# A change to a kernel

A Trainium2 kernel in raw Bass. Each change is traced through the code before it is run; then its result is given, and at the end why.

## The inputs

From the reference program:

~~~python
D_MODEL = 1024
BATCH = 1
SEQ = 256
DEPTH = 2
CTX_LEN = 256
GRID_W = 64
MLA_H = 6
Q_RANK = 256
KV_RANK = 128
NOPE_D = 64
ROPE_D = 32
V_D = 64
QK_D = NOPE_D + ROPE_D
ROPE_BASE = 10000.0
ML_H = 4
ML_D = 96
ML_W = ML_H * ML_D
ML_CONV = 3
ML_CHUNK = 64
NA_H = 4
NA_D = 64
NA_W = NA_H * NA_D
WIN_R = 8
WIN_C = 16
MLA_W = MLA_H * V_D
D_MIX = MLA_W + ML_W + NA_W
SPLIT_SIZES = (Q_RANK, KV_RANK, ROPE_D, ML_W, ML_W, 4 * ML_H, NA_W, NA_W, NA_W)
N_IN = Q_RANK + KV_RANK + ROPE_D + 2 * ML_W + 4 * ML_H + 3 * NA_W
N_EXPERTS = 16
N_GROUPS = 4
EXPERTS_PER_GROUP = N_EXPERTS // N_GROUPS
TOP_K = 2
D_FF_EXPERT = 256
Q_BLOCK = 128
EPS = 1e-6
kernel_name = "hybrid_mla_mlstm_natten_moe_dit"
~~~

The reference program's inputs, by name, type and shape:

~~~text
x: float32 [1, 256, 1024]
c: float32 [1, 1024]
ctx: float32 [1, 256, 1024]
c_ctx: float32 [1024]
w_mod: float32 [2, 1024, 6144]
b_mod: float32 [2, 6144]
norm1_g: float32 [2, 1024]
norm2_g: float32 [2, 1024]
w_in: float32 [2, 1024, 1968]
w_out: float32 [2, 1024, 1024]
mla_qnorm_g: float32 [2, 256]
mla_w_uq: float32 [2, 256, 576]
mla_kvnorm_g: float32 [2, 128]
mla_w_ukv: float32 [2, 128, 768]
mla_q_g: float32 [2, 96]
mla_k_g: float32 [2, 96]
ml_conv_w: float32 [2, 3, 384]
ml_conv_b: float32 [2, 384]
ml_w_q: float32 [2, 4, 96, 96]
ml_w_k: float32 [2, 4, 96, 96]
ml_w_v: float32 [2, 4, 96, 96]
ml_gate_b: float32 [2, 16]
ml_norm_g: float32 [2, 384]
ml_skip: float32 [2, 384]
na_q_g: float32 [2, 64]
na_k_g: float32 [2, 64]
na_rpb: float32 [2, 4, 15, 31]
router_w: float32 [1024, 16]
router_b: float32 [16]
moe_w1: float32 [2, 16, 1024, 256]
moe_w3: float32 [2, 16, 1024, 256]
moe_w2: float32 [2, 16, 256, 1024]
~~~

## The kernel

This version passes the check below. Parts that the changes do not touch are left out, as marked.

~~~python
from contextlib import ExitStack
import numpy as np
import concourse.bass as bass
from concourse import mybir
F32 = mybir.dt.float32
U32 = mybir.dt.uint32
ALU = mybir.AluOpType
ACT = mybir.ActivationFunctionType
AX = mybir.AxisListType
P = 128
D = 1024
KD = D // P
DEPTH = 2
L = 256
T = 4
TOK = T * P
EPS = 1e-6
Q_RANK, KV_RANK, ROPE_D, NOPE_D, V_D = 256, 128, 32, 64, 64
QK_D = NOPE_D + ROPE_D
# ... lines 20 to 25 stand in the diff
WIN_R, WIN_C = 8, 16
# ... lines 27 to 30 left out
OFF_Z = OFF_U + ML_W
# ... lines 32 to 59 left out
def rounds(l):
    if l < DEPTH - 1:
        return [(e,) for e in range(N_E)]
    return [(e, e + N_E // 2) for e in range(N_E // 2)]
# ... lines 64 to 71 left out
    at = [(jj, tt) for jj in range(T) for tt in tiles_q(l) if allowed(d, tt, jj)]
# ... lines 73 to 93 left out
def weight_pieces():
    out = []
    out += [("modk", 0, i) for i in range(MOD_FIRST)]
# ... lines 97 to 103 stand in the diff
    return [("mod", l, i) for i in range(MOD_FIRST, MODS)] + [("mod", l + 1, i) for i in range(MOD_FIRST)
# ... lines 105 to 111 left out
def spread(steps, fill):
    out, done = [], 0
# ... lines 114 to 139 left out
def make_schedule():
    s = []
    for l in range(DEPTH):
        tq = tiles_q(l)
        sq = sorted({t // 2 for t in tq})
        if l == 0:
# ... lines 146 to 148 left out
            for i in range(1, MOD_FIRST):
# ... lines 150 to 164 stand in the diff
        s += [("mgrid", l, 0, 0), ("mgrid", l, 0, 1), ("mst", l, 0), ("mmul", l, 0, 0)]
        for h in range(ML_H):
# ... lines 167 to 169 left out
            s += [late[h], ("mev", l, h, 0)] + ([("mhn", l, h - 1)] if h else [])
# ... lines 171 to 173 left out
            s += [("mev", l, h, 1), ("mln", l, h), turn(late[h])]
        late = late[ML_H:]
        n = MLN_MODS[l]
# ... lines 177 to 183 stand in the diff
            prep += ([("cT", l, t)] if now else []) + ([("uqn", l, t - 1)] if last else [])
            prep += ([("uqk", l, t)] if now else []) + ([("qkT", l, t - 1)] if last else [])
            prep += [("uqs", l, t)] if now else []
        late = late[n:]
        fill = [[p] + ([turn(late[i - 1])] if i else []) for i, p in enumerate(late)]
# ... lines 189 to 229 left out
def build(nc, a):
# ... lines 231 to 234 left out
    home, before, last_in = [], [], {}
# ... lines 236 to 248 left out
    def add(key, piece=None):
# ... lines 250 to 252 left out
    for st in schedule:
# ... lines 254 to 272 left out
        elif k in ("gT", "cols", "iota"):
# ... lines 274 to 302 left out
        elif k in ("S", "ET"):
# ... lines 304 to 306 left out
        elif k == "gbc":
            add(st + (0,))
# ... lines 309 to 315 stand in the diff
        elif k == "xT":
# ... lines 317 to 340 left out
    with ctx:
        def sb(name, cols, parts=P):
            return ctx.enter_context(nc.sbuf_tensor(name, [parts, cols], F32))
        def sem(name):
            return ctx.enter_context(nc.semaphore(name))
        bank = [ctx.enter_context(nc.psum_tensor(f"bank{i}", [P, 512], F32)) for i in range(8)]
        def view(reg, off, *shape, parts=P):
            n = int(np.prod(shape))
            ap = reg[0:parts, off:off + n]
            if len(shape) == 2:
                return ap.rearrange("p (a b) -> p a b", a=shape[0])
            if len(shape) == 3:
                return ap.rearrange("p (a b c) -> p a b c", a=shape[0], b=shape[1])
            return ap
        X = sb("X", T * D)
        Xv = view(X, 0, T, D)
        WORK = sb("WORK", 4096)
        XS = view(WORK, 0, T, D)
        H = sb("H", 4608)
# ... lines 360 to 375 stand in the diff
        QTM = [view(M, 1536 + 576 * i, MLA_H, QK_D) for i in (0, 1)]
        KTM = [view(M, 2688 + 576 * i, MLA_H, QK_D) for i in (0, 1)]
        QT = view(M, 3840, MLA_H, TOK, parts=QK_D)
        KT = view(M, 6912, MLA_H, TOK, parts=QK_D)
        VV = PRv[:, :, 0:MLA_H * V_D].rearrange("p t (h e) -> p t h e", h=MLA_H)
        XG = [view(M, 1024 * i, D) for i in (0, 1, 2)]
# ... lines 382 to 385 left out
        TABS = view(M, 3520, N_E, 4)
# ... lines 387 to 399 left out
        NKT = view(N_R, 1024, 2, TOK)
        BIAS = view(N_R, 2048, 2, NA_H, L)
        RINGW = sb("RINGW", SLOTS * 4096)
        W2R = sb("W2R", 2 * 2048)
# ... lines 404 to 418 left out
        COLS = sb("COLS", 3 * P)
# ... lines 420 to 433 left out
        BC = sb("BC", 2 * 352 + 16)
        GEMC = sb("GEMC", 4 * T * ML_H)
        GC = view(GEMC, 0, 4, T, ML_H)
        ST = sb("ST", 256)
        PAD = sb("PAD", 128, 56)
        RWT = sb("RWT", KD * N_E)
        RW = view(RWT, 0, KD, N_E)
        GATE = sb("GATE", T * N_E)
        GATEv = view(GATE, 0, T, N_E)
        RT = sb("RT", 448)
        LASTC = sb("LASTC", 16)
# ... lines 445 to 447 left out
        PAIRU = IDX[:, 2 * T + N_E:2 * T + 2 * N_E]
# ... lines 449 to 455 stand in the diff
        bc_nk = lambda l: BC[:, 352 * l + 256:352 * l + 320]
# ... lines 457 to 463 left out
        pairs = nc.dram_tensor("pairs", [2 * TOK, D], F32, kind="Internal").ap()
# ... lines 465 to 468 left out
        w2_loaded = [sem(f"w2_loaded_{i}") for i in range(6)]
        pack_loaded = sem("pack_loaded")
        params_loaded = sem("params_loaded")
        small_loaded = sem("small_loaded")
        x_loaded = sem("x_loaded")
        pad_loaded = sem("pad_loaded")
        rows_stored = sem("rows_stored")
# ... lines 476 to 496 left out
        uc_ready = sem("uc_ready")
# ... lines 498 to 501 left out
        hn_ready = sem("hn_ready")
# ... lines 503 to 521 left out
        mlt_ready = sem("mlt_ready")
# ... lines 523 to 539 left out
        def bank_of(key):
            return bank[job_at[key] % RING]
        def full_of(key):
            n = job_at[key]
            return full[n % RING], n // RING + 1
        def free_of(key):
            n = job_at[key]
            return free[n % RING], n // RING + 1
        def slot(p):
            h = home[piece_at[p]]
            return WORK[:, :] if h == SLOTS else M[:, 0:4096] if h > SLOTS else RINGW[:, 4096 * h:4096 * (h + 1)]
# ... lines 551 to 572 left out
        norm_n, mv_n, conv_n, mqk_n = order("norm"), order("mv"), order("conv"), order("mqk")
# ... lines 574 to 612 left out
            return ST[:, 240 + 4 * (h % 2):244 + 4 * (h % 2)]
# ... lines 614 to 620 stand in the diff
        def exps(u):
# ... lines 622 to 638 left out
        def rstd_width(s):
# ... lines 640 to 642 left out
                return len(tiles_q(s[1]))
            if s[0] == "cnorm":
                return 2
            return 12 if s[0] == "uqk" else 8
# ... lines 647 to 655 stand in the diff
        W2B = [W2R[:, 0:2048], W2R[:, 2048:4096], PR[:, 0:2048], PR[:, 2048:4096], N_R[:, 2048:4096], X[:, 0:2048]]
        w2_home, w2_user, used, user = {}, {}, [0] * 6, [None] * 6
        for l in range(DEPTH):
            for n, e in enumerate(e for es in rounds(l) for e in es):
# ... lines 660 to 665 left out
        def _(sp):
            def load_mod(p, done):
                c = 512 * p[2]
                sp.dma_start(slot(p).rearrange("p (k n) -> p k n", k=KD),
                             a["w_mod"][p[1]].rearrange("(k p) n -> p k n", p=P)[:, :, c:c + 512]).then_inc(done, 16)
# ... lines 671 to 674 left out
            def dense_weights(l):
# ... lines 676 to 678 left out
                with sp.If(over > 0):
                    sp.wait_ge(*full_of(("y", l, len(rounds(l)) - 1, 1)))
                    with sp.Fori(0, N_E) as e:
                        sp.wait_ge(dn[l]["acc"], e * nt + 1)
                        w13 = RINGW[:, 0:4096].rearrange("p (k n) -> p k n", k=KD)
                        w2 = RINGW[:, 4096:6144].rearrange("p (k n) -> p k n", k=2)
# ... lines 685 to 689 left out
                        sp.dma_start(w2, a["moe_w2"][l][e].rearrange("(k p) n -> p k n", p=P)).then_inc(
# ... lines 691 to 700 left out
            for i, p in enumerate(pieces):
                if p[0] == "w_u" and p[1]:
                    dense_weights(p[1] - 1)
                if p[0] == "w_z":
                    if p[1]:
                        for e in (N_E - 2, N_E - 1):
# ... lines 707 to 713 stand in the diff
                if i == 0:
# ... lines 715 to 732 left out
                dst, k, l = slot(p), p[0], p[1]
                done = slot_loaded[home[i]]
                w_in = a["w_in"][l].rearrange("(k p) n -> p k n", p=P)
                if k == "modk":
                    sp.dma_start(dst.rearrange("p (k n) -> p k n", k=2),
                                 a["w_mod"][l].rearrange("(k p) n -> p k n", p=P)[:, 2 * p[2]:2 * p[2] + 2, 0:4 * 512]
                                 ).then_inc(done, 16)
                elif k == "mod":
                    load_mod(p, done)
                elif k in ("w_u", "w_z", "w_A", "w_B", "w_C"):
# ... lines 743 to 757 stand in the diff
                        done, 16)
                    sp.dma_start(dst[:, KD * FF:2 * KD * FF],
                                 a["moe_w3"][l, e].rearrange("(p k) f -> p (k f)", p=P)).then_inc(done, 16)
                    for e in w2_after(l, e) if p != ("w13", DEPTH - 1, 0) else []:
                        if w2_user[(l, e)] and w2_user[(l, e)][0] == l:
                            sp.wait_ge(*full_of(last_job_of_piece[("w2",) + w2_user[(l, e)]]))
# ... lines 764 to 777 left out
        def _(pool):
            step = [0]
            def link(ins):
                step[0] += 1
                ins.then_inc(pool_step, 1)
                pool.wait_ge(pool_step, step[0])
# ... lines 784 to 791 left out
            for l in range(DEPTH):
                for dst, name in ((bc_qg(l), "mla_q_g"), (bc_kg(l), "mla_k_g"), (bc_nq(l), "na_q_g"),
                                  (bc_nk(l), "na_k_g"), (bc_gb(l), "ml_gate_b")):
                    pool.dma_start(dst, a[name][l].partition_broadcast(P)).then_inc(params_loaded, 16)
# ... lines 796 to 836 left out
            for s in schedule:
# ... lines 838 to 841 left out
                    pool.tensor_tensor(r[:, 0:w], m[:, 0:w], POOL_HALF[:, 0:w], ALU.pow).then_inc(rstd_ready, 1)
                k, l = s[0], layer_of(s)
                if k == "gates":
                    if l == 0:
                        prepare_dram()
                    if l:
                        pool.wait_ge(nmax_ready, max(UNIT_AT[u] for u in UNITS if u[1] == l - 1) + 1)
                    load_bias(l)
                elif k == "mgrid":
                    _, _, h, d = s
                    sign = 1 if d == 0 else -1
                    for i, t in enumerate(tiles_q(l)[::2]):
# ... lines 854 to 891 left out
        def _(act):
            step = [0]
            def link(ins):
                step[0] += 1
                ins.then_inc(act_step, 1)
                act.wait_ge(act_step, step[0])
# ... lines 898 to 901 left out
            def pack(r0, r1, c, n, src):
                act.dma_start(PACK[r0:r1, c:c + n], src).then_inc(pack_loaded, 16)
            for l in range(DEPTH):
                r = 64 * l
                pack(r, r + 48, 0, P, a["b_mod"][l].rearrange("(r p) -> r p", p=P))
                pack(r + 48, r + 56, 0, P, a["norm1_g"][l].rearrange("(r p) -> r p", p=P))
                pack(r + 56, r + 64, 0, P, a["norm2_g"][l].rearrange("(r p) -> r p", p=P))
                pack(16 + 3 * l, 18 + 3 * l, P, P, a["mla_qnorm_g"][l].rearrange("(r p) -> r p", p=P))
# ... lines 910 to 917 stand in the diff
                k, l = s[0], layer_of(s)
                if k == "mod":
# ... lines 920 to 923 left out
                    act.activation(MROW[n % 2], bank_of(s)[:, :], ACT.Copy).then_inc(free_of(s)[0], 1)
# ... lines 925 to 934 left out
                elif k == "hT" and s[4] % 2:
# ... lines 936 to 938 left out
                    for i in (0, 1):
                        kk = 2 * kp + i
                        ins = act.activation(HT[:, kk, st * L:(st + 1) * L], bank_of(s)[:, i * L:(i + 1) * L],
                                             ACT.Identity, scale=AMv[l][:, w - 1, kk, st:st + 1],
                                             bias=MODv[l][:, 24 * (w - 1) + kk, st:st + 1])
# ... lines 944 to 950 stand in the diff
                    act.activation(PRv[:, s[3], c:c + n], bank_of(s)[:, 0:n], ACT.Copy).then_inc(free_of(s)[0], 1)
# ... lines 952 to 958 stand in the diff
                    fa = GEM[:, 0:2, :]
                    link(act.activation(fa, fa, ACT.Exp, scale=-1.0))
                    act.activation(fa, fa, ACT.Ln, bias=1.0).then_inc(lf_ready, 1)
                    act.wait_ge(em_in, l + 1)
                    act.activation(GEM[:, 2:4, :], GEM[:, 2:4, :], ACT.Exp, scale=-1.0).then_inc(em_ready, 1)
                elif k == "mv" and s[2] % 2:
                    act.wait_ge(*full_of(s))
                    act.activation(MV[:, s[2], :, 0:ML_D],
                                   bank_of(s)[:, 0:ML_W].rearrange("p (h e) -> p h e", h=ML_H),
                                   ACT.Copy).then_inc(free_of(s)[0], 1)
                elif k == "conv":
                    act.wait_ge(conv_acc, conv_n[s])
                    act.activation(conv_tmp(s), UC[:, s[2], :], ACT.Tanh).then_inc(conv_tanh, 1)
                elif k == "mqk":
# ... lines 973 to 976 left out
                    act.activation(MK[:, s[2], :], bank_of(key)[0:ML_D, :], ACT.Copy,
                                   scale=ML_D ** -0.5).then_inc(free_of(key)[0], 1)
                elif k == "mgrid":
                    _, _, h, d = s
                    mu = bank_of(s)
# ... lines 982 to 988 stand in the diff
                            ins = act.activation(grid(l, h, d, j, t0, t1), mu[:, t0 * P:t1 * P], ACT.Exp,
# ... lines 990 to 1005 left out
                elif k == "cnorm":
                    t = s[2]
                    m = ssq_cols(s)
                    act.wait_ge(*free_of(("pP", l, "A", t)))
# ... lines 1010 to 1018 left out
                elif k == "uqk":
# ... lines 1020 to 1024 left out
                    if isq:
                        for i in (0, 1):
                            key = s + ("q", i)
                            act.wait_ge(*full_of(key))
                            act.activation(QTM[t % 2][:, 3 * i:3 * i + 3, :],
                                           bank_of(key)[:, 0:288].rearrange("p (h e) -> p h e", h=3),
                                           ACT.Copy).then_inc(free_of(key)[0], 1)
# ... lines 1032 to 1038 left out
                    act.activation(VV[:, t, 3:6, :], kvv[:, :, NOPE_D:], ACT.Copy).then_inc(free_of(key)[0], 1)
# ... lines 1040 to 1047 left out
                elif k == "nT":
# ... lines 1049 to 1053 left out
                    act.activation(NKT[:, :, t * P:(t + 1) * P], bk[:, 2:4, :], ACT.Copy).then_inc(free_of(s)[0], 1)
                elif k == "qkT":
                    for key in qkT_jobs(s):
                        if key[3] == "k":
                            act.wait_ge(*full_of(key))
                            hh = 3 * key[4]
                            act.activation(KT[:, hh:hh + 3, s[2] * P:(s[2] + 1) * P],
                                           bank_of(key)[0:QK_D, 0:384].rearrange("p (h t) -> p h t", h=3),
                                           ACT.Copy).then_inc(free_of(key)[0], 1)
                elif k == "S":
# ... lines 1064 to 1068 left out
                        act.wait_ge(pv_done, pv_at[("mpv", l, ML_H - 1, 1)])
# ... lines 1070 to 1076 stand in the diff
                    u = UNIT_AT[s[1:]]
# ... lines 1078 to 1082 left out
                    act.activation(turned(u)[:, 0:nkt, :].rearrange("p a b -> p (a b)"),
                                   bank_of(s)[:, 0:nkt * P], ACT.Copy).then_inc(free_of(s)[0], 1)
                elif k == "router":
                    act.wait_ge(*full_of(s))
                    act.activation(RROW[:, 0:L], bank_of(s)[0:N_E, 0:L], ACT.Tanh, scale=0.5).then_inc(
                        free_of(s)[0], 1)
                elif k == "gbc":
                    for i in (0, 1):
                        act.wait_ge(*full_of(s + (i,)))
                        act.activation(GB[:, s[3], 512 * i:512 * i + 512], bank_of(s + (i,))[:, :],
                                       ACT.Copy).then_inc(free_of(s + (i,))[0], 1)
                elif k == "gbc2":
                    act.wait_ge(resid_ready, resid_at[("wo", l, tiles_q(l)[-1])])
                    for st in sorted({t // 2 for t in tiles_q(l)}):
                        for i in (0, 1):
                            key = s + (st, i)
                            act.wait_ge(*full_of(key))
                            act.activation(GB[:, st, 512 * i:512 * i + 512], bank_of(key)[:, :],
                                           ACT.Copy).then_inc(free_of(key)[0], 1)
                elif k == "h2T":
                    _, _, t, n = s
                    act.wait_ge(*full_of(s))
                    act.activation(h2_row(l, t).rearrange("p (k j) -> p j k", k=KD)[:, 64 * n:64 * n + 64, :],
                                   bank_of(s)[:, :].rearrange("p (j k) -> p j k", k=KD), ACT.Copy).then_inc(
# ... lines 1107 to 1111 left out
                elif k == "xT":
# ... lines 1113 to 1116 left out
                    act.activation(XGT[n % 2][:, 4:8, :].rearrange("p k t -> p (k t)"), bank_of(s + (1,))[:, :],
                                   ACT.Copy).then_inc(free_of(s + (1,))[0], 1)
                elif k == "ab":
# ... lines 1120 to 1123 left out
                    act.activation(TH[n % 2], bank_of(s)[:, 0:FF], ACT.Tanh, scale=0.5).then_inc(moe_tanh, 1)
                elif k == "yT":
# ... lines 1126 to 1130 left out
                    act.activation(HIDT[n % 2].rearrange("p k t -> p (k t)"), bank_of(key)[:, 0:FF],
                                   ACT.Copy).then_inc(free_of(key)[0], 1)
                elif k == "y":
# ... lines 1134 to 1138 left out
                    if s[2] < DIRECT:
                        act.wait_ge(index_ready, l + 1)
                        act.activation(YO[n % 2][:, 512:1024], bank_of(key)[:, :], ACT.Copy,
                                       scale=TABS[:, s[2], 1:2]).then_inc(free_of(key)[0], 1)
                    else:
                        act.activation(YO[n % 2][:, 512:1024], bank_of(key)[:, :], ACT.Copy).then_inc(
# ... lines 1145 to 1155 left out
                elif k == "dense":
                    nt = len(tiles_q(l))
                    over = act.value_load(OVER[0:1, :])
                    with act.If(over > 0):
                        with act.Fori(0, N_E) as e:
                            for i in range(nt):
                                act.wait_ge(dn[l]["ab"], e * nt + (i + 1))
                                act.activation(TH[0], bank[0][:, 0:FF], ACT.Tanh, scale=0.5).then_inc(
# ... lines 1164 to 1166 left out
        def _(pe):
# ... lines 1168 to 1171 left out
            def flip(out, in_):
                k = in_.shape[0]
                return pe.transpose(out, in_, IDENT[0:k, 0:k])
# ... lines 1175 to 1181 left out
            flip(bank[7][:, 0:16], CIN[0:16, :]).then_inc(cond_full, 1)
            pe.wait_ge(csilu_ready, 2)
            for s in schedule:
                k, l = s[0], layer_of(s)
                tq = tiles_q(l)
                c0 = 0 if l < DEPTH - 1 else L
# ... lines 1188 to 1226 left out
                elif k == "hT":
# ... lines 1228 to 1230 left out
                    for i in (0, 1):
                        for tt in (0, 1):
                            kk = 2 * kp + i
# ... lines 1234 to 1236 left out
                elif k in ("pu", "pz"):
# ... lines 1238 to 1240 left out
                    if k == "pu" and s[2] == 0:
                        for st in (0, 1):
                            for kp in range(4):
                                pe.wait_ge(*free_of(("hT", l, 1, st, kp)))
# ... lines 1245 to 1251 stand in the diff
                    _, _, w, t = s
# ... lines 1253 to 1255 left out
                    wv = slot(("w_" + w, l))[:, 0:KD * n].rearrange("p (k n) -> p k n", k=KD)
# ... lines 1257 to 1269 left out
                elif k == "cols":
                    open_bank(s)
                    pe.wait_ge(rows_ready, l + 1)
                    for q in range(4):
                        for t in range(T):
                            o = (q * T + t) * ML_H
                            ins = flip(bank_of(s)[:, o:o + ML_H], GEM[:, q, t * P:(t + 1) * P])
                    ins.then_inc(full_of(s)[0], 1)
                elif k == "mv":
                    t = s[2]
# ... lines 1280 to 1302 stand in the diff
                    pe.wait_ge(*free_of(("mqk", l, h, "k")))
                    for j in range(T):
                        q0 = c0 if j < 2 else L
# ... lines 1306 to 1319 left out
                elif k == "mpv":
# ... lines 1321 to 1327 left out
                    for t in tq:
                        js = [j for j in range(T) if allowed(d, t, j)]
                        for j in js:
                            ins = pe.matmul(acc[:, t * 97:t * 97 + 97], grid(l, h, d, j, t, t + 1),
# ... lines 1332 to 1342 stand in the diff
                    open_bank(s)
                    pe.wait_ge(cn_ready, cn_n[("cnorm", l, t)])
                    for c in range(0 if t in tq else 2, 3):
                        ins = flip(bank_of(s)[:, c * P:(c + 1) * P], PRv[:, t, c * P:(c + 1) * P])
# ... lines 1347 to 1373 left out
                elif k == "nT":
                    t = s[2]
                    open_bank(s)
                    pe.wait_ge(na_ready, nan_n[("nan", l, t)])
# ... lines 1378 to 1380 left out
                elif k == "S":
# ... lines 1382 to 1384 left out
                    if h == 0 and t == tq[0]:
                        for tt in range(T):
# ... lines 1387 to 1389 left out
                            else:
                                pe.wait_ge(*free_of(("nT", l, tt)))
                    if b == 0:
                        q, kk = QT[:, h, t * P:(t + 1) * P], KT[:, h, 0:nk]
                    else:
                        r = (h % 2) * NA_D
                        q = NQT[r:r + NA_D, h // 2, t * P:(t + 1) * P]
                        kk = NKT[r:r + NA_D, h // 2, 0:nk]
                    pe.matmul(bank_of(s)[:, 0:nk], q, kk, start=True, stop=True).then_inc(full_of(s)[0], 1)
# ... lines 1399 to 1407 left out
                elif k == "PV":
# ... lines 1409 to 1414 left out
                    for i in range(nkt):
                        for j, w in ((0, u - 1), (1, u)):
                            hh = h - 1 + j
# ... lines 1418 to 1441 left out
                        ins.then_inc(full_of(key)[0], 1)
# ... lines 1443 to 1461 stand in the diff
                    open_bank(s)
                    for kp in range(4):
                        pe.wait_ge(*free_of(("hT", l, 2, st, kp)))
                    for kk in range(KD):
                        ins = pe.matmul(bank_of(s)[0:N_E, 0:L], RW[:, kk, :], HT[:, kk, st * L:(st + 1) * L],
                                        start=kk == 0, stop=kk == KD - 1)
# ... lines 1468 to 1563 left out
                elif k == "dense":
# ... lines 1565 to 1567 left out
                    with pe.If(over > 0):
# ... lines 1569 to 1572 left out
                        w2 = RINGW[:, 4096:6144].rearrange("p (k n) -> p k n", k=2)
# ... lines 1574 to 1594 left out
        def _(dve):
            step = [0]
            def link(ins):
                step[0] += 1
                ins.then_inc(dve_step, 1)
                dve.wait_ge(dve_step, step[0])
# ... lines 1601 to 1607 left out
            dve.tensor_copy(COLS[:, :], bank[6][:, 0:3 * P]).then_inc(cols_ready, 1)
# ... lines 1609 to 1615 stand in the diff
                return m[:, 0:w], r[:, 0:w]
# ... lines 1617 to 1620 left out
            for s in schedule:
                k, l = s[0], layer_of(s)
                tq = tiles_q(l)
                c0 = 0 if l < DEPTH - 1 else L
                if k == "modT":
# ... lines 1626 to 1628 left out
                    parts = bank_of(s)[:, :].rearrange("p (c g m) -> p c m g", c=4, g=4)[:, :, 0:2, :]
# ... lines 1630 to 1642 left out
                elif k == "norm":
# ... lines 1644 to 1647 left out
                    dve.tensor_scalar(mm, m[:, 0:1], 1.0 / D, EPS, ALU.mult, ALU.add).then_inc(mean_ready, 1)
                    dve.wait_ge(rstd_ready, rstd_at[s])
                    dve.tensor_scalar(XS[:, t, :], Xv[:, t, :], rr, None, ALU.mult).then_inc(xs_ready, 1)
                elif k == "hT" and s[4] % 2 == 0:
# ... lines 1652 to 1654 left out
                    for i in (0, 1):
                        kk = 2 * kp + i
                        ins = dve.tensor_scalar(HT[:, kk, st * L:(st + 1) * L], bank_of(s)[:, i * L:(i + 1) * L],
                                                AMv[l][:, w - 1, kk, st:st + 1], MODv[l][:, 24 * (w - 1) + kk, st:st + 1],
                                                ALU.mult, ALU.add)
# ... lines 1660 to 1666 stand in the diff
                    dve.tensor_copy(PRv[:, s[3], c:c + n], bank_of(s)[:, 0:n]).then_inc(free_of(s)[0], 1)
# ... lines 1668 to 1674 stand in the diff
                        dve.wait_ge(params_loaded, 16 * PARAM_DMAS)
# ... lines 1676 to 1680 left out
                    for t in range(T):
                        dve.wait_ge(*free_of(("pP", l, "B", t)))
# ... lines 1683 to 1685 left out
                elif k == "gT":
# ... lines 1687 to 1689 left out
                    r0 = (t // 2) * L + (1 - t % 2) * P
                    dve.tensor_copy(ROW[:, 0:2, t * P:(t + 1) * P], bk[:, 0:2, :])
                    dve.tensor_copy(ROW[:, 2:4, r0:r0 + P], bk[:, 2:4, ::-1]).then_inc(free_of(s)[0], 1)
# ... lines 1693 to 1731 left out
                elif k == "mv" and s[2] % 2 == 0:
                    dve.wait_ge(*full_of(s))
                    dve.tensor_copy(MV[:, s[2], :, 0:ML_D],
                                    bank_of(s)[:, 0:ML_W].rearrange("p (h e) -> p h e", h=ML_H)).then_inc(
                        free_of(s)[0], 1)
                elif k == "conv":
# ... lines 1738 to 1744 stand in the diff
                    link(dve.scalar_tensor_tensor(o2[:, :, 1:L], u2[:, :, 0:L - 1], w0, o2[:, :, 1:L], ALU.mult,
                                                  ALU.add))
                    dve.scalar_tensor_tensor(o2[:, :, 0:L - 1], u2[:, :, 1:L], w2, o2[:, :, 0:L - 1], ALU.mult,
                                             ALU.add).then_inc(conv_acc, 1)
                    dve.wait_ge(conv_tanh, conv_n[s])
                    dve.wait_ge(conv_acc, conv_n[s])
                    dve.scalar_tensor_tensor(UC[:, h, :], conv_tmp(s), 1.0, UC[:, h, :], ALU.add,
                                             ALU.mult).then_inc(uc_ready, 1)
                elif k == "mqk":
                    h = s[2]
                    key = s + ("q",)
# ... lines 1756 to 1762 stand in the diff
                    n = grid_n[key]
# ... lines 1764 to 1817 left out
                elif k == "mhn":
# ... lines 1819 to 1823 left out
                    for i in range(nt):
                        x_ = HS[:, tq[0] + i, h * ML_D:(h + 1) * ML_D]
                        ins = dve.tensor_scalar(x_, x_, less_mean(h)[:, i:i + 1], r[:, i:i + 1], ALU.add, ALU.mult)
                    ins.then_inc(hn_ready, 1)
                elif k == "mlT":
# ... lines 1829 to 1840 stand in the diff
                    mm, rr = rstd(s, 0)
# ... lines 1842 to 1917 left out
                elif k == "qkT":
                    for key in qkT_jobs(s):
                        if key[3] == "q":
                            dve.wait_ge(*full_of(key))
                            hh = 3 * key[4]
# ... lines 1923 to 1925 left out
                elif k == "nan":
                    t = s[2]
                    isq = t in tq
                    dve.wait_ge(*free_of(("pP", l, "B", t)))
                    dve.wait_ge(*free_of(("pP", l, "C", t)))
# ... lines 1931 to 2210 left out
~~~

## The check

Each version is built for the chip and then run in the instruction-level simulator with its race detector on. The run must end, and the outputs must be finite and agree with the reference within bounds. A version can fail by a data race, a semaphore race, a deadlock, NaN or inf, wrong values, a read of memory that it has not written, or a refusal by the build. The simulator fills memory that was never written with NaN and refuses most reads of bytes that still belong to an earlier tile. The race detector takes semaphore waits and drains, with what follows from them, as order. Queue order serves between TensorE's matmuls and transposes, except in the row-tile case below; on another engine it does not order a compute instruction's write after an earlier compute instruction's read, whatever the distance. It also counts as data races, when nothing orders them, two engines on one PSUM bank and 32-partition quadrant, reads included; two matmuls from different row tiles of one tiling mode into one bank and quadrant; and two Pool instructions in which different Q7 cores both read or both write the same 16 partitions, the cores being counted from each operand's start partition. A wait on an engine's compute instruction covers its earlier compute instructions. Most reads of SBUF or PSUM bytes last written under another tensor's name are refused, padding included.

## Change 1, to the kernel above

~~~diff
--- before.py
+++ after.py
@@ -20,6 +20,8 @@
 MLA_H = 6
 ML_H, ML_D = 4, 96
 ML_W = ML_H * ML_D
+ML_C = ML_W // 128
+HEAD_ROWS = [[(0, 0, 96)], [(0, 96, 128), (1, 0, 64)], [(1, 64, 128), (2, 0, 32)], [(2, 32, 64), (2, 64, 128)]]
 NA_H, NA_D = 4, 64
 NA_W = NA_H * NA_D
 GRID = 64
@@ -97,7 +99,7 @@
     for l in range(DEPTH):
         out += [("w_u", l), ("w_B", l), ("w_A", l), ("w_C", l), ("w_z", l)]
         out += late_mods(l)
-        out += [("wo_mla", l), ("wo_ml", l), ("wo_na", l)]
+        out += [("wo_a", l), ("wo_b", l)]
         out += [("w13", l, e) for es in rounds(l) for e in es]
     return out
 def late_mods(l):
@@ -150,15 +152,15 @@
                 s += [("mod", l, i), ("modT", l, i - 1)]
             s += [("modT", l, MOD_FIRST - 1), ("modfin", l, 1)]
         s += [("hT", l, 1, st, kp) for st in (0, 1) for kp in range(4)]
-        s += [("pu", l, h) for h in range(ML_H)]
+        s += [("pu", l, c) for c in range(ML_C)]
         s += [("pP", l, "B", t) for t in range(T)] + [("gates", l)]
         s += [("pP", l, "A", 0)] + [("gT", l, t) for t in range(T)] + [("pP", l, "A", 1), ("rows", l)]
         s += [("pP", l, "A", 2), ("cnorm", l, 0), ("pP", l, "A", 3), ("cnorm", l, 1), ("pP", l, "C", 0)]
         s += [("conv", l, 0), ("pP", l, "C", 1), ("cnorm", l, 2), ("cnorm", l, 3), ("conv", l, 1)]
         s += [("pP", l, "C", 2), ("nan", l, 0), ("nan", l, 1), ("conv", l, 2)]
-        s += [("pP", l, "C", 3), ("cols", l), ("nan", l, 2), ("conv", l, 3)] + ([("iota", l)] if l == 0 else [])
+        s += [("pP", l, "C", 3), ("cols", l), ("nan", l, 2)] + ([("iota", l)] if l == 0 else [])
         s += [("mv", l, t) for t in range(T)] + [("pz", l, 0), ("nan", l, 3), ("pz", l, 1)]
-        s += [("mqk", l, 0), ("nT", l, 0), ("pz", l, 2), ("mqk", l, 1), ("nT", l, 1), ("pz", l, 3)]
+        s += [("mqk", l, 0), ("nT", l, 0), ("pz", l, 2), ("mqk", l, 1), ("nT", l, 1)]
         s += [("mqk", l, 2), ("nT", l, 2), ("mqk", l, 3), ("nT", l, 3)]
         late = late_mods(l)
         turn = lambda m: ("modT",) + m[1:]
@@ -177,7 +179,7 @@
         s += [late[0], ("mln2", l, ML_H - 1), ("mhn", l, ML_H - 1)]
         for i in range(1, n):
             s += [late[i], turn(late[i - 1])]
-        s += [turn(late[n - 1])] + [("mlT", l, h) for h in range(ML_H)]
+        s += [turn(late[n - 1])] + [("mlT", l, c) for c in range(ML_C)]
         prep = []
         for t in range(T + 1):
             now, last = t < T, t > 0
@@ -309,7 +311,7 @@
             add(st + (1,))
         elif k == "wo":
             add(st)
-            for p in ("wo_mla", "wo_ml", "wo_na"):
+            for p in ("wo_a", "wo_b"):
                 last_job_of_piece[(p, l)] = st
         elif k in ("router", "rT", "h2T", "pfx"):
             add(st)
@@ -360,16 +362,16 @@
         HT = view(H, 0, KD, TOK)
         MLAT = view(H, 0, 3, TOK)
         HS = view(H, 0, T, ML_W)
-        MLT = view(H, 1536, ML_H, TOK, parts=ML_D)
+        MLT = view(H, 1536, ML_C, TOK)
         NAT = view(H, 3584, 2, TOK)
         NAT_ = view(H, 3584, 2 * TOK)
         PR = sb("PROJ", T * PW)
         PRv = view(PR, 0, T, PW)
         M = sb("BRANCH", 9984)
-        UT = view(M, 0, ML_H, TOK, parts=ML_D)
-        MQ = UT
-        ZS = view(M, 2048, ML_H, TOK, parts=ML_D)
-        UC = view(M, 4096, ML_H, TOK, parts=ML_D)
+        UT = view(M, 0, ML_C, TOK)
+        MQ = view(M, 0, ML_H, TOK, parts=ML_D)
+        ZS = view(M, 2048, ML_C, TOK)
+        UC = view(M, 4096, ML_C, TOK)
         MK = view(M, 6144, ML_H, TOK, parts=ML_D)
         MV = view(M, 8192, T, ML_H, 97)
         CT = view(M, 0, 3, TOK)
@@ -449,7 +451,7 @@
         OVER = IDX[:, 2 * T + 2 * N_E:2 * T + 2 * N_E + 1]
         assert nc.sbuf_bytes_remaining >= 0
         c2 = lambda r: COLS[:, P + r:P + r + 1]
-        c96 = lambda r, n=1: COLS[0:ML_D, 2 * P + r:2 * P + r + n]
+        c3 = lambda r, n=1: COLS[:, 2 * P + r:2 * P + r + n]
         bc_qg = lambda l: BC[:, 352 * l:352 * l + 96]
         bc_kg = lambda l: BC[:, 352 * l + 96:352 * l + 192]
         bc_nq = lambda l: BC[:, 352 * l + 192:352 * l + 256]
@@ -614,7 +616,7 @@
         def h2_row(l, t):
             return XS[:, t, :] if l < DEPTH - 1 else XG[t - 2]
         def conv_tmp(s):
-            return WORK[0:ML_D, 512 * (s[2] % 2):512 * (s[2] % 2) + TOK]
+            return WORK[:, 512 * (s[2] % 2):512 * (s[2] % 2) + TOK]
         def ssq_cols(s):
             o = 176 + 2 * (ssq_at[s] % 4)
             return ST[:, o:o + 2]
@@ -647,9 +649,7 @@
         SMALL_PARTS = 5
         def small_views(l):
             s = W2R
-            wq = s[0:ML_D, 0:384].rearrange("p (h e) -> p h e", h=ML_H)
-            wk = s[0:ML_D, 384:768].rearrange("p (h e) -> p h e", h=ML_H)
-            wv = s[0:ML_D, 768:1152].rearrange("p (h e) -> p h e", h=ML_H)
+            wq, wk, wv = [s[:, 384 * i:384 * i + ML_C * ML_D].rearrange("p (c e) -> p c e", c=ML_C) for i in range(3)]
             uq = s[:, 1152:2304].rearrange("p (k n) -> p k n", k=2)
             ukv = s[:, 2304:3072]
             return wq, wk, wv, uq, ukv
@@ -707,7 +707,8 @@
                             sp.wait_ge(*full_of(last_job_of_piece[("w2", p[1] - 1, e)]))
                     wq, wk, wv, uq, ukv = small_views(p[1])
                     for w, name in ((wq, "ml_w_q"), (wk, "ml_w_k"), (wv, "ml_w_v")):
-                        sp.dma_start(w, a[name][p[1]].rearrange("h d e -> d h e")).then_inc(small_loaded, 16)
+                        sp.dma_start(w, a[name][p[1]].rearrange("h d e -> (h d) e").rearrange(
+                            "(c p) e -> p c e", p=P)).then_inc(small_loaded, 16)
                     sp.dma_start(uq, a["mla_w_uq"][p[1]].rearrange("(k p) n -> p k n", p=P)).then_inc(
                         small_loaded, 16)
                     sp.dma_start(ukv, a["mla_w_ukv"][p[1]]).then_inc(small_loaded, 16)
@@ -743,15 +744,10 @@
                     c, n = {"w_u": (OFF_U, ML_W), "w_z": (OFF_Z, ML_W)}.get(k) or CHUNK[k[-1]][:2]
                     sp.dma_start(dst[:, 0:KD * n].rearrange("p (k n) -> p k n", k=KD),
                                  w_in[:, :, c:c + n]).then_inc(done, 16)
-                elif k == "wo_mla":
-                    sp.dma_start(dst[:, 0:3 * D].rearrange("p (k n) -> p k n", k=3),
-                                 a["w_out"][l][0:384, :].rearrange("(k p) n -> p k n", p=P)).then_inc(done, 16)
-                elif k == "wo_ml":
-                    sp.dma_start(dst[0:ML_D, :].rearrange("p (k n) -> p k n", k=ML_H),
-                                 a["w_out"][l][384:768, :].rearrange("(k p) n -> p k n", p=ML_D)).then_inc(done, 16)
-                elif k == "wo_na":
-                    sp.dma_start(dst[:, 0:2 * D].rearrange("p (k n) -> p k n", k=2),
-                                 a["w_out"][l][768:1024, :].rearrange("(k p) n -> p k n", p=P)).then_inc(done, 16)
+                elif k in ("wo_a", "wo_b"):
+                    r = 512 * (k == "wo_b")
+                    sp.dma_start(dst.rearrange("p (k n) -> p k n", k=4),
+                                 a["w_out"][l][r:r + 512, :].rearrange("(k p) n -> p k n", p=P)).then_inc(done, 16)
                 else:
                     e = p[2]
                     sp.dma_start(dst[:, 0:KD * FF], a["moe_w1"][l, e].rearrange("(p k) f -> p (k f)", p=P)).then_inc(
@@ -910,8 +906,8 @@
                 pack(18 + 3 * l, 19 + 3 * l, P, P, a["mla_kvnorm_g"][l:l + 1, :])
                 q = 24 * l
                 for o, name in ((0, "ml_norm_g"), (4, "ml_skip"), (8, "ml_conv_b")):
-                    pack(q + o, q + o + 4, 2 * P, ML_D, a[name][l].rearrange("(r p) -> r p", p=ML_D))
-                pack(q + 12, q + 24, 2 * P, ML_D, a["ml_conv_w"][l].rearrange("k (r p) -> (k r) p", p=ML_D))
+                    pack(q + o, q + o + ML_C, 2 * P, P, a[name][l].rearrange("(r p) -> r p", p=P))
+                pack(q + 12, q + 12 + 3 * ML_C, 2 * P, P, a["ml_conv_w"][l].rearrange("k (r p) -> (k r) p", p=P))
             act.wait_ge(cond_full, 1)
             act.activation(RT[:, 128:144], bank[7][:, 0:16], ACT.Tanh, scale=0.5).then_inc(csilu_ready, 1)
             for s in schedule:
@@ -944,7 +940,7 @@
                     ins.then_inc(free_of(s)[0], 1)
                 elif k == "pu" and s[2] % 2:
                     act.wait_ge(*full_of(s))
-                    act.activation(UT[:, s[2], :], bank_of(s)[0:ML_D, :], ACT.Copy).then_inc(free_of(s)[0], 1)
+                    act.activation(UT[:, s[2], :], bank_of(s)[:, :], ACT.Copy).then_inc(free_of(s)[0], 1)
                 elif k == "pP" and s[3] % 2:
                     act.wait_ge(*full_of(s))
                     c, n = p_cols(s)
@@ -952,7 +948,7 @@
                 elif k == "pz":
                     act.wait_ge(*full_of(s))
                     c0 = 0 if l < DEPTH - 1 else L
-                    act.activation(ZS[:, s[2], c0:TOK], bank_of(s)[0:ML_D, c0:TOK], ACT.Tanh, scale=0.5).then_inc(
+                    act.activation(ZS[:, s[2], c0:TOK], bank_of(s)[:, c0:TOK], ACT.Tanh, scale=0.5).then_inc(
                         zs_tanh, 1)
                 elif k == "rows":
                     act.wait_ge(lfa_ready, l + 1)
@@ -982,7 +978,7 @@
                     act.wait_ge(*full_of(s))
                     if grid_n[s] > 3:
                         act.wait_ge(pv_done, mpv_before(s))
-                    act.wait_ge(uc_ready, conv_n[("conv", l, ML_H - 1)])
+                    act.wait_ge(uc_ready, conv_n[("conv", l, ML_C - 1)])
                     act.wait_ge(gc_ready, l + 1)
                     for j in [j for j in range(T) if j in tiles_q(l)] + [j for j in range(T) if j not in tiles_q(l)]:
                         for t0, t1 in runs(l, d, j, True):
@@ -1070,7 +1066,7 @@
                     if u >= 4:
                         act.wait_ge(*full_of(("ET",) + UNITS[u - 4]))
                     if b == 1:
-                        act.wait_ge(*full_of(("mlT", l, ML_H - 1)))
+                        act.wait_ge(*full_of(("mlT", l, ML_C - 1)))
                     act.activation(exps(u)[:, 0:nk], bank_of(s)[:, 0:nk], ACT.Exp, bias=neg_max(u),
                                    accum_out=exp_sums(u, 1)).then_inc(free_of(s)[0], 1)
                 elif k == "ET" and (s[1] == 1 or s[4] % 2):
@@ -1245,7 +1241,7 @@
                     w = slot(piece)[:, 0:KD * ML_W].rearrange("p (k n) -> p k n", k=KD)
                     b0 = 0 if k == "pu" else c0
                     for kk in range(KD):
-                        ins = pe.matmul(bank_of(s)[0:ML_D, b0:TOK], w[:, kk, s[2] * ML_D:(s[2] + 1) * ML_D],
+                        ins = pe.matmul(bank_of(s)[:, b0:TOK], w[:, kk, s[2] * P:(s[2] + 1) * P],
                                         HT[:, kk, b0:TOK], start=kk == 0, stop=kk == KD - 1)
                     ins.then_inc(full_of(s)[0], 1)
                 elif k == "pP":
@@ -1280,23 +1276,30 @@
                     open_bank(s)
                     pe.wait_ge(small_loaded, 16 * SMALL_PARTS * (l + 1))
                     if t == 0:
-                        for h in range(ML_H):
-                            pe.wait_ge(*free_of(("pu", l, h)))
+                        for c in range(ML_C):
+                            pe.wait_ge(*free_of(("pu", l, c)))
                     wv = small_views(l)[2]
                     for h in range(ML_H):
-                        ins = pe.matmul(bank_of(s)[:, h * ML_D:(h + 1) * ML_D], UT[:, h, t * P:(t + 1) * P],
-                                        wv[:, h, :], start=True, stop=True)
+                        rows = HEAD_ROWS[h]
+                        for c, r0, r1 in rows:
+                            ins = pe.matmul(bank_of(s)[:, h * ML_D:(h + 1) * ML_D], UT[r0:r1, c, t * P:(t + 1) * P],
+                                            wv[r0:r1, c, :], start=(c, r0, r1) == rows[0], stop=(c, r0, r1) == rows[-1])
                     ins.then_inc(full_of(s)[0], 1)
                 elif k == "mqk":
                     h = s[2]
                     wq, wk = small_views(l)[0:2]
-                    pe.wait_ge(uc_ready, conv_n[("conv", l, h)])
+                    rows = HEAD_ROWS[h]
+                    pe.wait_ge(uc_ready, conv_n[("conv", l, rows[-1][0])])
                     open_bank(s + ("q",))
-                    pe.matmul(bank_of(s + ("q",))[0:ML_D, c0:TOK], wq[:, h, :], UC[:, h, c0:TOK], start=True,
-                              stop=True).then_inc(full_of(s + ("q",))[0], 1)
+                    for c, r0, r1 in rows:
+                        ins = pe.matmul(bank_of(s + ("q",))[0:ML_D, c0:TOK], wq[r0:r1, c, :], UC[r0:r1, c, c0:TOK],
+                                        start=(c, r0, r1) == rows[0], stop=(c, r0, r1) == rows[-1])
+                    ins.then_inc(full_of(s + ("q",))[0], 1)
                     open_bank(s + ("k",))
-                    pe.matmul(bank_of(s + ("k",))[0:ML_D, :], wk[:, h, :], UC[:, h, :], start=True,
-                              stop=True).then_inc(full_of(s + ("k",))[0], 1)
+                    for c, r0, r1 in rows:
+                        ins = pe.matmul(bank_of(s + ("k",))[0:ML_D, :], wk[r0:r1, c, :], UC[r0:r1, c, :],
+                                        start=(c, r0, r1) == rows[0], stop=(c, r0, r1) == rows[-1])
+                    ins.then_inc(full_of(s + ("k",))[0], 1)
                 elif k == "mst":
                     h = s[2]
                     pe.wait_ge(*free_of(("mqk", l, h, "q")))
@@ -1332,11 +1335,11 @@
                                             MV[:, j, h, :], start=j == js[0], stop=j == js[-1])
                     ins.then_inc(pv_done, 1)
                 elif k == "mlT":
-                    h = s[2]
+                    c = s[2]
                     open_bank(s)
-                    pe.wait_ge(hn_ready, ML_H * l + h + 1)
+                    pe.wait_ge(hn_ready, ML_H * l + c + 2)
                     for t in tq:
-                        ins = flip(bank_of(s)[0:ML_D, t * P:(t + 1) * P], HS[:, t, h * ML_D:(h + 1) * ML_D])
+                        ins = flip(bank_of(s)[:, t * P:(t + 1) * P], HS[:, t, c * P:(c + 1) * P])
                     ins.then_inc(full_of(s)[0], 1)
                 elif k == "cT":
                     t = s[2]
@@ -1443,19 +1446,17 @@
                 elif k == "wo":
                     t, n = s[2:]
                     if (t, n) == (tq[0], 0):
-                        for p in ("wo_mla", "wo_ml", "wo_na"):
+                        for p in ("wo_a", "wo_b"):
                             pe.wait_ge(*loaded((p, l)))
-                        pe.wait_ge(mlt_ready, ML_H * (l + 1))
+                        pe.wait_ge(mlt_ready, ML_C * (l + 1))
                         pe.wait_ge(acc_free, acc_at[[u for u in acc_jobs if u[0] == "OM" and u[2] == l][-1]] + 1)
-                    wm = slot(("wo_mla", l))[:, 0:3 * D].rearrange("p (k n) -> p k n", k=3)
-                    wl = slot(("wo_ml", l))[0:ML_D, :].rearrange("p (k n) -> p k n", k=ML_H)
-                    wn = slot(("wo_na", l))[:, 0:2 * D].rearrange("p (k n) -> p k n", k=2)
-                    terms = [(MLAT, wm, i) for i in range(3)] + [(MLT, wl, i) for i in range(4)] + [
-                        (NAT, wn, i) for i in range(2)]
+                    wa, wb = [slot((p, l)).rearrange("p (k n) -> p k n", k=4) for p in ("wo_a", "wo_b")]
+                    terms = [(MLAT, i) for i in range(3)] + [(MLT, i) for i in range(ML_C)] + [(NAT, i) for i in range(2)]
                     open_bank(s)
-                    for i, (m, w, c) in enumerate(terms):
+                    for i, (m, c) in enumerate(terms):
                         ins = pe.matmul(bank_of(s)[:, :], m[:, c, t * P:(t + 1) * P],
-                                        w[:, c, 512 * n:512 * n + 512], start=i == 0, stop=i == len(terms) - 1)
+                                        (wa, wb)[i // 4][:, i % 4, 512 * n:512 * n + 512], start=i == 0,
+                                        stop=i == len(terms) - 1)
                     ins.then_inc(full_of(s)[0], 1)
                 elif k == "router":
                     st = s[2]
@@ -1609,7 +1610,7 @@
             dve.wait_ge(cols_ready, 1)
             for l in range(DEPTH):
                 q = 2 * P + 24 * l
-                link(dve.tensor_scalar(COLS[0:ML_D, q + 8:q + 24], COLS[0:ML_D, q + 8:q + 24], 0.5, None, ALU.mult))
+                link(dve.tensor_scalar(COLS[:, q + 8:q + 24], COLS[:, q + 8:q + 24], 0.5, None, ALU.mult))
             def rstd(s, n):
                 w = rstd_width(s)
                 m, r = stat(rstd_at[s])
@@ -1660,7 +1661,7 @@
                     ins.then_inc(free_of(s)[0], 1)
                 elif k == "pu" and s[2] % 2 == 0:
                     dve.wait_ge(*full_of(s))
-                    dve.tensor_copy(UT[:, s[2], :], bank_of(s)[0:ML_D, :]).then_inc(free_of(s)[0], 1)
+                    dve.tensor_copy(UT[:, s[2], :], bank_of(s)[:, :]).then_inc(free_of(s)[0], 1)
                 elif k == "pP" and s[3] % 2 == 0:
                     dve.wait_ge(*full_of(s))
                     c, n = p_cols(s)
@@ -1668,7 +1669,7 @@
                 elif k == "pz":
                     dve.wait_ge(zs_tanh, pz_n[s])
                     dve.scalar_tensor_tensor(ZS[:, s[2], c0:TOK], ZS[:, s[2], c0:TOK], 1.0,
-                                             bank_of(s)[0:ML_D, c0:TOK], ALU.add, ALU.mult).then_inc(
+                                             bank_of(s)[:, c0:TOK], ALU.add, ALU.mult).then_inc(
                         free_of(s)[0], 1)
                 elif k == "gates":
                     if l == 0:
@@ -1738,7 +1739,7 @@
                     h = s[2]
                     dve.wait_ge(*free_of(("pu", l, h)))
                     q = 24 * l
-                    b, w0, w1, w2 = (c96(q + 8 + h), c96(q + 12 + h), c96(q + 16 + h), c96(q + 20 + h))
+                    b, w0, w1, w2 = [c3(q + o + h) for o in (8, 12, 12 + ML_C, 12 + 2 * ML_C)]
                     u2 = UT[:, h, :].rearrange("p (s t) -> p s t", s=2)
                     o2 = UC[:, h, :].rearrange("p (s t) -> p s t", s=2)
                     link(dve.tensor_scalar(UC[:, h, :], UT[:, h, :], w1, b, ALU.mult, ALU.add))
@@ -1756,7 +1757,8 @@
                     dve.wait_ge(*full_of(key))
                     dve.tensor_copy(MQ[:, h, c0:TOK], bank_of(key)[0:ML_D, c0:TOK]).then_inc(free_of(key)[0], 1)
                     dve.wait_ge(*full_of(s + ("k",)))
-                    link(dve.tensor_scalar(UC[:, h, :], UC[:, h, :], c96(24 * l + 4 + h), None, ALU.mult))
+                    if h:
+                        link(dve.tensor_scalar(UC[:, h - 1, :], UC[:, h - 1, :], c3(24 * l + 3 + h), None, ALU.mult))
                 elif k == "mmul":
                     _, _, h, d = s
                     key = ("mgrid", l, h, d)
@@ -1829,12 +1831,12 @@
                     h = s[2]
                     dve.wait_ge(*full_of(s))
                     o = MLT[:, h, c0:TOK]
-                    link(dve.scalar_tensor_tensor(o, bank_of(s)[0:ML_D, c0:TOK], c96(24 * l + h),
+                    link(dve.scalar_tensor_tensor(o, bank_of(s)[:, c0:TOK], c3(24 * l + h),
                                                   UC[:, h, c0:TOK], ALU.mult, ALU.add))
                     tick(dve, free_of(s)[0])
                     dve.scalar_tensor_tensor(o, o, 0.5, ZS[:, h, c0:TOK], ALU.mult, ALU.mult).then_inc(mlt_ready, 1)
-                    if h == ML_H - 1:
-                        dve.wait_ge(mlt_ready, ML_H * (l + 1))
+                    if h == ML_C - 1:
+                        dve.wait_ge(mlt_ready, ML_C * (l + 1))
                 elif k == "cnorm":
                     t = s[2]
                     m = ssq_cols(s)
~~~

### Trace

1. Hunks in order.
- `ML_C` = 384 // 128 = 3; `HEAD_ROWS` maps each 96-row head onto (chunk, r0, r1) pieces.
- `weight_pieces` and the job table: `wo_a`, `wo_b` replace three pieces.
- Schedule: `pu`, `conv`, `pz`, `mlT` run for 0..2; index 3 is dropped.
- `MLT`, `UT`, `ZS`, `UC` become [128, 3, 512]; `MQ` stays [96, 4, 512] at M 0.
- `c3`, `conv_tmp`, `wq/wk/wv` go to 128 partitions; the small weights load as "(c p) e -> p c e".
- `w_out` loads as two 512-row pieces.
- `pack`: 3 rows at q, q+4, q+8, and 9 rows at q+12, each 128 wide.
- ScalarE `pu`, `pz` read 128 partitions; `uc_ready` and `mlT` waits use index 2.
- TensorE `pu/pz` write 128 partitions; `mv`, `mqk` accumulate over `HEAD_ROWS[h]` into one bank; `mlT` waits `hn_ready`; `wo` has 8 terms.
- VectorE: COLS scaling on 128 partitions, `pu`, `pz`, `conv` columns, skip multiply moved to chunk h-1, `mlT` counts.

2. Does `HEAD_ROWS` cover the heads? Head 0 is rows 0..95. Head 1 is rows 96..191: chunk 0 96:128, chunk 1 0:64. Head 2 is 192..287: chunk 1 64:128, chunk 2 0:32. Head 3 is 288..383: chunk 2 32:64 and 64:128. The weight load puts row c*128+p at partition p, slot c, so `wv[r0:r1, c, :]` pairs with `UT[r0:r1, c, ...]`. The arithmetic is right.

3. Are the operands legal? The Trainium skill, "TensorE: Matmul & The Clock Gate", states that the row tile comes from the start partition of `lhsT`/`rhs`, at 0/32/64/96. Starts here are 0, 96, 0, 64, 0, 32, 64, equal on both operands. K is 96, 32, 64, 64, 32, 32, 64; each piece starts at a multiple of its power-of-two size, or at 0. No refusal follows from the printed lines.

4. `mv`, t = 0: is the bank written from different row tiles without order? All matmuls target `bank_of(s)`, partitions 0..127, so all four quadrants:
- h=0: rows 0:96, columns 0:96, tile at row 0, K=96.
- h=1: rows 96:128 (K=32, tile at 96), then rows 0:64 (K=64, tile at 0), columns 96:192.
- h=2: rows 64:128 (K=64, tile at 64), then rows 0:32 (K=32, tile at 0), columns 192:288.
- h=3: rows 32:64 (K=32, tile at 32), then rows 64:128 (K=64, tile at 64), columns 288:384.

Within each head the two pieces differ in K, hence in tiling mode. Across heads they do not: h=1's second matmul (K=64, row 0) is directly followed by h=2's first (K=64, row 64). h=2's second (K=32, row 0) is directly followed by h=3's first (K=32, row 32). The output is M=128 in all cases, so each pair shares one tiling mode and has different row tiles.

The loop body holds only `pe.matmul(...)`. The sole increment, `ins.then_inc(full_of(s)[0], 1)`, comes after the loop, and no `pe.wait_ge` or drain stands between the matmuls. The Trainium skill, "PSUM — Partial Sum Buffer", states that different row tiles may not access one bank at once, that software has to synchronise them, and that disjoint columns in one bank and quadrant still collide. The check excludes row tiles from TensorE queue order. The two adjacent pairs are therefore an unordered conflict on every schedule, first at ("mv", 0, 0).

5. Accumulation flags in `mv`. Each head's `start=True` clears the bits of the bank after the previous head's group is complete; its second piece adds onto columns the first piece set. Values would be right if ordered.

6. `mqk`. h=1 writes `bank[0:96]` from K=32 at 96 and K=64 at 0, again mixed modes; q and k use separate banks. This stands later in the schedule than `mv` in any case. The wait `uc_ready >= conv_n[(conv, l, rows[-1][0])]` gives chunk 0, 1, 2, 2 for h=0..3; VectorE increments in order, so the wait covers the earlier chunk.

7. Does anything fail before `mv`? `pack` now leaves rows q+3, q+7, q+11 and q+21..q+23 of `PACK` columns 256:384 unwritten. The passing version wrote only columns 256:352 of that block, yet VectorE copies `bank[6][:, 0:3 * P]` whole into `COLS`. How `PACK` is cleared and transposed is left out. The scaling line now reads `COLS[:, q+8:q+24]`, bytes that the copy wrote under the name `COLS`. Columns q+11 and q+21..23 are scaled but never used by `c3`. The DMA count per layer stays 3 + 1, so `pack_loaded` keeps its target.

8. `conv` columns. "k (r p) -> (k r) p" puts tap k, chunk r at row q+12+3k+r; reads use q+12+h, q+15+h, q+18+h and bias q+8+h. For h=2, l=1: rows 38, 41, 44 and 34, all packed. These agree.

9. `pu`, `pz`. `w[:, kk, c*128:(c+1)*128]` for c=2 ends at 384 = `ML_W`. Evacuation: c=0, 2 on VectorE, c=1 on ScalarE. `mv` waits `free_of(("pu", l, c))` for all three.

10. `MQ` over `UT`. `MQ[:, 0]` overwrites M 0:512 on 96 partitions after `full_of(("mqk", l, 0, "q"))`. That matmul follows every `mv` on TensorE, and a wait on it covers earlier TensorE instructions. `conv` reads of `UT` are on VectorE: `conv` 2 waits `conv_acc` after its last read. Closed by those waits.

11. Skip multiply. At h=1, chunk 0 is scaled with `c3(24l+4)` after `full_of(k)` of head 1, the last reader of chunk 0. h=2 scales chunk 1 with q+5, h=3 chunk 2 with q+6. Each follows the last TensorE reader, and ScalarE's tanh read is covered through `conv_tanh`.

12. `mlT`. Chunk c spans HS columns 128c..128c+127: c=0 needs heads 0-1 (count 2), c=2 needs heads 2-3 (count 4); `ML_H*l + c + 2` gives 2, 3, 4. `mlt_ready` rises 3 per layer, matching `ML_C*(l+1)`. `MLT` occupies H 1536:3072, clear of `HS` and `NAT`.

13. `wo`. Terms 0..2 are rows 0..383, 3..5 rows 384..767, 6..7 rows 768..1023; term i uses piece i//4, slot i%4, rows 128i. A slot holds 4096 floats = 4 × 1024. All K=128 at row 0. Two pieces instead of three shift the ring assignment, whose tables are left out.

14. Weighing. Indices, counts and waits in steps 5 to 13 hold on the printed lines. The unwritten `PACK` rows are only a possible earlier fault, resting on unseen lines, and a builder refusal of a row tile at 96 has no support in the rule cited. The fault of step 4 is certain: in ("mv", 0, 0), K=64 matmuls at rows 0 and 64, then K=32 matmuls at rows 0 and 32, write one bank and quadrant with no wait between. The run is expected to stop with a data race there.

Verdict before the run: it fails with a data race (chance of passing: 7 in 100).

### Result

The version failed with a data race.

~~~text
PsumBankConflict: PSUM bank conflict (core 0): PE WRITE(bank1) and the earlier PE WRITE(bank1) both use PSUM bank 1, partitions 0-31, and nothing orders them: the earlier instruction is PE instruction #240 and engine PE is only synchronized with PE instructions through #196. PSUM collision: two Tensor Engine matmuls from different row tiles (stationary operands at SBUF partitions 0 and 64, tiling mode 64x128) write the same PSUM bank quadrant (partitions 0-127 and 0-127) without ordering. The PE array runs different row tiles of one tiling mode concurrently; on trn2 this is NRT error 1004 (PSUM_COLLISION) at 4 or more fp32 columns per matmul and silently wrong sums at 1-2 columns.
Prior Instruction I-2701 :  PE Matmult out=[dt.float32@bank1_set+96:[[512, 128], [1, 96]]] in=[dt.float32@W2R_set+864:[[4096, 64], [1, 96]], dt.float32@BRANCH_set+512:[[9984, 64], [1, 128]]] start_tensor_calc=False stop_tensor_calc=True tile_size=(64, 128) tile_position=(0, 0) 
Current Instruction I-2702 :  PE Matmult out=[dt.float32@bank1_set+192:[[512, 128], [1, 96]]] in=[dt.float32@W2R_set+263008:[[4096, 64], [1, 96]], dt.float32@BRANCH_set+639488:[[9984, 64], [1, 128]]] start_tensor_calc=True stop_tensor_calc=False tile_size=(64, 128) tile_position=(64, 0) 
~~~

## Trying a fix

Step 4 found it. I-2701 is head 1's K=64 piece at partition 0, columns 96:192; I-2702 is head 2's K=64 piece at partition 64, columns 192:288. Both write bank1 in mode 64x128, with synchronization only through #196. Completion waits between heads are needed.

~~~diff
--- before.py
+++ after.py
@@ -523,4 +523,5 @@
         gc_ready = sem("gc_ready")
         mlt_ready = sem("mlt_ready")
+        mv_heads = sem("mv_heads")
         slots_blank = sem("slots_blank")
         h2_stored = sem("h2_stored")
@@ -1285,4 +1286,7 @@
                             ins = pe.matmul(bank_of(s)[:, h * ML_D:(h + 1) * ML_D], UT[r0:r1, c, t * P:(t + 1) * P],
                                             wv[r0:r1, c, :], start=(c, r0, r1) == rows[0], stop=(c, r0, r1) == rows[-1])
+                        if h < ML_H - 1:
+                            ins.then_inc(mv_heads, 1)
+                            pe.wait_ge(mv_heads, (ML_H - 1) * (T * l + t) + h + 1)
                     ins.then_inc(full_of(s)[0], 1)
                 elif k == "mqk":
~~~

Each head's last matmul must complete before the next head writes the bank, which also orders the K=32 pieces at 96, 0 and 32. Inside a head the modes differ, in `mv` and `mqk` alike. The count rises 3 per tile, 12 per layer, and each wait follows its own increment. One more semaphore is used. The main risk is a later fault that the first one hid, such as a slot or count in left-out lines. Chance of passing: 77 in 100.

The patched version passed the check.

The run confirms that the in-head pieces and the mixed modes in `mqk` pass the check as they stand. The patch cures the fault in `mv`. Of its three waits per tile, the one after head 0 looks spare, since K=96 shares no tiling mode with head 1's pieces, but no run tested it alone. The patched version was not run on a chip.

## Why change 1 failed

The rule is that two matmuls from different row tiles of one tiling mode may not write one PSUM bank and quadrant unordered. The check states it, and the Trainium skill, "PSUM — Partial Sum Buffer", agrees. In the original kernel every head read from partition 0, one row tile, so queue order protected the loop.

A chip would be harmed too: that skill page gives error 1004 from 4 fp32 columns per matmul, and these write 96.

The trace in hindsight. Step 4 decided it. The message does not name the layer; layer 0 is likely.

Step 9's split of the evacuation holds for `pu` alone: for `pz`, ScalarE writes the tanh and VectorE then reads and frees the bank, for every chunk.

Steps 7 and 13 rested on left-out lines. The first run reached `mv`, so the builder accepted the row tile at 96 (step 3), and the unwritten `PACK` rows (step 7) stopped nothing earlier. The patched version keeps that packing, the ring assignment of step 13 and the mixed-mode pieces of `mqk` in step 6, and it passed.

To carry over. When a change slices matmul operands at different start partitions, list each matmul's K, row position and output bank in issue order, across heads as well as within one. Two with the same tile size, different rows and one bank and quadrant need a wait or an explicit drain between them, separate banks or quadrants, or one row tile, as with full-height zero-padded operands.
